# Moving the Winograd weight sums Q2 and Q4 of both FFNs from the Vector engine to GpSimd

A Trainium2 kernel in raw Bass, reviewed for correctness before it was run.

## The reference

~~~python
import jax, jax.numpy as jnp
from jax import lax
import numpy as np
D_MODEL = 1024
BATCH = 1
SEQ = 512
DEPTH = 1
DEC_BATCH = 8
DEC_SEQ = 8
PAST_LEN = 4096
PAGE_SIZE = 128
MIX_WIDTH = D_MODEL
SGU_WIDTH = MIX_WIDTH // 2
CONV_WIDTH = MIX_WIDTH - SGU_WIDTH
SGU_HEADS = 4
SGU_HEAD_DIM = SGU_WIDTH // SGU_HEADS
CHUNK = 128
CONV_K = 31
MEM_TOKENS = 256
X_HEADS = 4
X_HEAD_DIM = D_MODEL // X_HEADS
FFN_DIM = 4 * D_MODEL
IN_COLS = 2 * SGU_WIDTH + 2 * CONV_WIDTH
EPS = 1e-6
kernel_name = 'hymba_sgu_conformer_macaron_decoder_step'
def rms_norm(x, g):
    xf = x.astype(jnp.float32)
    y = xf * lax.rsqrt(jnp.mean(xf * xf, axis=-1, keepdims=True) + EPS)
    return (y * g.astype(jnp.float32)).astype(x.dtype)
def layer_norm(x, g, b):
    xf = x.astype(jnp.float32)
    mu = jnp.mean(xf, axis=-1, keepdims=True)
    xc = xf - mu
    y = xc * lax.rsqrt(jnp.mean(xc * xc, axis=-1, keepdims=True) + EPS)
    return (y * g.astype(jnp.float32) + b.astype(jnp.float32)).astype(x.dtype)
def macaron_ffn(x, g_pre, w_gate, w_up, w_down, g_post):
    n = rms_norm(x, g_pre)
    f = (jax.nn.silu(n @ w_gate) * (n @ w_up)) @ w_down
    return x + 0.5 * rms_norm(f, g_post)
def spatial_gate(u, v, w_s, b_s):
    bsz, L, _ = v.shape
    n_chunks = -(-L // CHUNK)
    pad = n_chunks * CHUNK - L
    vp = jnp.pad(v, ((0, 0), (0, pad), (0, 0))).reshape(bsz, n_chunks, CHUNK, SGU_HEADS, SGU_HEAD_DIM)
    causal = jnp.tril(jnp.ones((CHUNK, CHUNK), dtype=bool))
    ws = jnp.where(causal, w_s, jnp.zeros_like(w_s))
    s = jnp.einsum('hij,bnjhd->bnihd', ws, vp) + b_s.T[:, :, None]
    s = s.reshape(bsz, n_chunks * CHUNK, SGU_WIDTH)[:, :L]
    return u * s
def causal_dwconv(a, left, w, b):
    full = jnp.concatenate([left, a], axis=1)
    y = lax.conv_general_dilated(full, w[:, None, :], window_strides=(1,), padding='VALID',
                                 dimension_numbers=('NWC', 'WIO', 'NWC'),
                                 feature_group_count=a.shape[-1])
    return y + b, full[:, -(CONV_K - 1):]
def token_mixing(h, conv_left, g_pre, w_in, sgu_ln_g, sgu_ln_b, w_s, b_s,
                 conv_w, conv_b, conv_ln_g, conv_ln_b, w_out, g_post):
    n = rms_norm(h, g_pre)
    z = n @ w_in
    u, v, a, gate = jnp.split(z, [SGU_WIDTH, 2 * SGU_WIDTH, 2 * SGU_WIDTH + CONV_WIDTH], axis=-1)
    v = layer_norm(v, sgu_ln_g, sgu_ln_b)
    out_a = spatial_gate(u, v, w_s, b_s)
    glu = a * jax.nn.sigmoid(gate)
    c, conv_state = causal_dwconv(glu, conv_left, conv_w, conv_b)
    out_b = jax.nn.silu(layer_norm(c, conv_ln_g, conv_ln_b))
    o = jnp.concatenate([out_a, out_b], axis=-1) @ w_out
    L = v.shape[1]
    rows = L - ((L - 1) // CHUNK) * CHUNK
    return h + rms_norm(o, g_post), conv_state, v[:, L - rows:]
def memory_kv(mem, g_mem, w_k, w_v):
    bsz, m, _ = mem.shape
    mn = rms_norm(mem, g_mem)
    k = (mn @ w_k).reshape(bsz, m, X_HEADS, X_HEAD_DIM)
    v = (mn @ w_v).reshape(bsz, m, X_HEADS, X_HEAD_DIM)
    return k, v
def cross_attend(h, k, v, g_pre, w_q, w_o, g_post):
    bsz, L, _ = h.shape
    n = rms_norm(h, g_pre)
    q = (n @ w_q).reshape(bsz, L, X_HEADS, X_HEAD_DIM)
    s = jnp.einsum('blhd,bmhd->bhlm', q, k).astype(jnp.float32) * (X_HEAD_DIM ** -0.5)
    p = jax.nn.softmax(s, axis=-1).astype(v.dtype)
    o = jnp.einsum('bhlm,bmhd->blhd', p, v).reshape(bsz, L, X_HEADS * X_HEAD_DIM)
    return h + rms_norm(o @ w_o, g_post)
def setup_inputs(seed: int = 0) -> dict:
    key = jax.random.key(seed)
    ks = iter(jax.random.split(key, 48))
    def nrm(shape, scale):
        return jax.random.normal(next(ks), shape, jnp.float32) * scale
    def gain(shape):
        return 1.0 + nrm(shape, 0.02)
    L = DEPTH
    d = D_MODEL
    return {
        'x_prompt': nrm((BATCH, SEQ, d), 1.0),
        'x_sample': nrm((DEC_BATCH, DEC_SEQ, d), 1.0),
        'mem_prompt': nrm((BATCH, MEM_TOKENS, d), 1.0),
        'cache_mem_k': nrm((L, DEC_BATCH, MEM_TOKENS, X_HEADS, X_HEAD_DIM), 1.0),
        'cache_mem_v': nrm((L, DEC_BATCH, MEM_TOKENS, X_HEADS, X_HEAD_DIM), 1.0),
        'state_conv': nrm((L, DEC_BATCH, CONV_K - 1, CONV_WIDTH), 0.5),
        'ffn1_g_pre': gain((L, d)),
        'ffn1_w_gate': nrm((L, d, FFN_DIM), d ** -0.5),
        'ffn1_w_up': nrm((L, d, FFN_DIM), d ** -0.5),
        'ffn1_w_down': nrm((L, FFN_DIM, d), FFN_DIM ** -0.5),
        'ffn1_g_post': gain((L, d)),
        'mix_g_pre': gain((L, d)),
        'mix_w_in': nrm((L, d, IN_COLS), d ** -0.5),
        'sgu_ln_g': gain((L, SGU_WIDTH)),
        'sgu_ln_b': nrm((L, SGU_WIDTH), 0.02),
        'sgu_w_s': nrm((L, SGU_HEADS, CHUNK, CHUNK), CHUNK ** -0.5),
        'sgu_b_s': 1.0 + nrm((L, SGU_HEADS, CHUNK), 0.02),
        'conv_w': nrm((L, CONV_K, CONV_WIDTH), CONV_K ** -0.5),
        'conv_b': nrm((L, CONV_WIDTH), 0.02),
        'conv_ln_g': gain((L, CONV_WIDTH)),
        'conv_ln_b': nrm((L, CONV_WIDTH), 0.02),
        'mix_w_out': nrm((L, MIX_WIDTH, d), MIX_WIDTH ** -0.5),
        'mix_g_post': gain((L, d)),
        'mem_g': gain((L, d)),
        'xattn_g_pre': gain((L, d)),
        'xattn_w_q': nrm((L, d, X_HEADS * X_HEAD_DIM), d ** -0.5),
        'xattn_w_k': nrm((L, d, X_HEADS * X_HEAD_DIM), d ** -0.5),
        'xattn_w_v': nrm((L, d, X_HEADS * X_HEAD_DIM), d ** -0.5),
        'xattn_w_o': nrm((L, X_HEADS * X_HEAD_DIM, d), (X_HEADS * X_HEAD_DIM) ** -0.5),
        'xattn_g_post': gain((L, d)),
        'ffn2_g_pre': gain((L, d)),
        'ffn2_w_gate': nrm((L, d, FFN_DIM), d ** -0.5),
        'ffn2_w_up': nrm((L, d, FFN_DIM), d ** -0.5),
        'ffn2_w_down': nrm((L, FFN_DIM, d), FFN_DIM ** -0.5),
        'ffn2_g_post': gain((L, d)),
    }
def reference(x_prompt, x_sample, mem_prompt, cache_mem_k, cache_mem_v, state_conv,
              ffn1_g_pre, ffn1_w_gate, ffn1_w_up, ffn1_w_down, ffn1_g_post,
              mix_g_pre, mix_w_in, sgu_ln_g, sgu_ln_b, sgu_w_s, sgu_b_s,
              conv_w, conv_b, conv_ln_g, conv_ln_b, mix_w_out, mix_g_post,
              mem_g, xattn_g_pre, xattn_w_q, xattn_w_k, xattn_w_v, xattn_w_o, xattn_g_post,
              ffn2_g_pre, ffn2_w_gate, ffn2_w_up, ffn2_w_down, ffn2_g_post):
    def run_layer(x, conv_left, mem_k, mem_v, l):
        h = macaron_ffn(x, ffn1_g_pre[l], ffn1_w_gate[l], ffn1_w_up[l], ffn1_w_down[l], ffn1_g_post[l])
        h, conv_state, chunk_v = token_mixing(
            h, conv_left, mix_g_pre[l], mix_w_in[l], sgu_ln_g[l], sgu_ln_b[l], sgu_w_s[l], sgu_b_s[l],
            conv_w[l], conv_b[l], conv_ln_g[l], conv_ln_b[l], mix_w_out[l], mix_g_post[l])
        h = cross_attend(h, mem_k, mem_v, xattn_g_pre[l], xattn_w_q[l], xattn_w_o[l], xattn_g_post[l])
        h = macaron_ffn(h, ffn2_g_pre[l], ffn2_w_gate[l], ffn2_w_up[l], ffn2_w_down[l], ffn2_g_post[l])
        return h, conv_state, chunk_v
    hp, hs = x_prompt, x_sample
    mk_p, mv_p, cs_p, cs_s, cv_p, cv_s = [], [], [], [], [], []
    for l in range(DEPTH):
        k_p, v_p = memory_kv(mem_prompt, mem_g[l], xattn_w_k[l], xattn_w_v[l])
        left_p = jnp.zeros((hp.shape[0], CONV_K - 1, CONV_WIDTH), hp.dtype)
        hp, conv_p, chunk_p = run_layer(hp, left_p, k_p, v_p, l)
        hs, conv_s, chunk_s = run_layer(hs, state_conv[l], cache_mem_k[l], cache_mem_v[l], l)
        mk_p.append(k_p)
        mv_p.append(v_p)
        cs_p.append(conv_p)
        cs_s.append(conv_s)
        cv_p.append(chunk_p)
        cv_s.append(chunk_s)
    return (hp, hs, jnp.stack(mk_p), jnp.stack(mv_p), jnp.stack(cs_p), jnp.stack(cs_s),
            jnp.stack(cv_p), jnp.stack(cv_s))
_drawn_inputs = setup_inputs
def setup_inputs(seed=0):
    import zlib
    import numpy as np
    out = dict(_drawn_inputs(seed))
    spreads = {}
    factors = {'ffn1_g_pre': 3.885,
     'ffn1_g_post': 5.909,
     'sgu_ln_g': 8.091,
     'sgu_ln_b': 8.57,
     'sgu_b_s': 4.702,
     'conv_b': 4.197,
     'conv_ln_g': 7.084,
     'conv_ln_b': 8.0,
     'mix_g_post': 4.064,
     'mem_g': 2.911,
     'xattn_g_pre': 4.992,
     'xattn_g_post': 18.973,
     'ffn2_g_pre': 28.985,
     'ffn2_g_post': 47.087}
    for name, (base, spread) in spreads.items():
        noise = np.random.default_rng([zlib.crc32(name.encode()), seed]).standard_normal(out[name].shape)
        drawn = base * np.exp(spread * noise) if base else spread * noise
        out[name] = __import__('jax').numpy.asarray(drawn.astype(out[name].dtype))
    for name, factor in factors.items():
        out[name] = (out[name] * factor).astype(out[name].dtype)
    return out
~~~

## The kernel before

This version passed the check below.

Parts that the change does not touch are left out, as marked.

~~~python
from contextlib import ExitStack
import concourse.bass as bass
from concourse import mybir
F32 = mybir.dt.float32
F32R = mybir.dt.float32r
ACT = mybir.ActivationFunctionType
ALU = mybir.AluOpType
AX_X = mybir.AxisListType.X
ds = bass.ds
PARTS = 2
PDT = F32R
PRODUCTS = [(0, 0), (0, 1), (1, 0)]
P = 128
D = 1024
KT = D // P
FFN = 4096
SEQ = 512
NB = 8
DEC = 8
T = SEQ + NB * DEC
HALF = T // 2
BLOCKS = FFN // D
MEM = 256
MT = MEM // P
HEADS = 4
SGW = 512
CW = 512
CT = CW // P
TAPS = 31
LEFT = TAPS - 1
GLU_S = LEFT + SEQ
GLU_W = GLU_S + NB * (LEFT + DEC)
EPS = 1e-6
TT = 5
JOBS_PER_BLOCK = 3 * KT
SLABS_PER_BLOCK = JOBS_PER_BLOCK // 2
GROUPS = 8
KH = KT // 2
RAW = 2
# ... lines 40 to 101 left out
def build(nc, a, out):
# ... lines 103 to 112 left out
    with ctx:
        def sb(name, shape, dt=F32):
            return ctx.enter_context(nc.sbuf_tensor(name, shape, dt))
        def views(name, *tiles):
            size = 0
            found = {}
            for group in tiles:
                used = 0
                with ExitStack() as inner:
                    for n, shape, dt in group:
                        found[n] = inner.enter_context(nc.sbuf_tensor(n, shape, dt))
# ... lines 124 to 130 left out
        def sem(name):
            return ctx.enter_context(nc.semaphore(name))
# ... lines 133 to 181 left out
        slots = [ctx.enter_context(nc.psum_tensor(f"slot{i}", [P, 2, 512], F32)) for i in range(4)]
# ... lines 183 to 185 left out
        STAGE = {"ffn1": 0, "ffn2": 1}
# ... lines 187 to 193 left out
        ROOTS = {"plain": (1.0, 0), "half": (4.0, 1), "query": (float(D // HEADS), 2)}
        GAINS = ["ffn1_g_pre", "ffn1_g_post", "mix_g_pre", "mix_g_post", "mem_g", "xattn_g_pre",
# ... lines 196 to 215 left out
        a11_hi, q13_hi, q2_hi, a2_hi, q4_hi = (sem(x) for x in ("a11_hi", "q13_hi", "q2_hi", "a2_hi", "q4_hi"))
        a11_lo, q13_lo, q2_lo, a2_lo, q4_lo = (sem(x) for x in ("a11_lo", "q13_lo", "q2_lo", "a2_lo", "q4_lo"))
        q13_sum, q2_sum, q4_sum = (sem(x) for x in ("q13_sum", "q2_sum", "q4_sum"))
        p1_done, p5_done, p6_done, p2_done, p7_done, p4_done = (sem(f"p{i}_done") for i in (1, 5, 6, 2, 7, 4))
        p1_copied, p6_copied, p7_copied, c22_done = (sem(x) for x in ("p1_copied", "p6_copied", "p7_copied", "c22_done"))
# ... lines 221 to 231 left out
        PER_NORM = {"squared": KT, "recip": 1, "summed": 3, "hi": KT, "ready": KT, "scaled": KT, "done": KT}
# ... lines 233 to 274 left out
        VECTORS = ([(8 * k, 8, a[name].rearrange("l (t p) -> (l t) p", p=P)) for k, name in enumerate(GAINS)]
# ... lines 276 to 287 left out
        KV = [j for name, count in (("k0", 2), ("k2", 2), ("k4", 4), ("v0", 6), ("v6", 2))
# ... lines 289 to 291 left out
        WINOGRAD = [pl.base[name][0] + b * JOBS_PER_BLOCK + i for name in ("ffn1", "ffn2") for b in range(BLOCKS)
                    for i in range(0 if b else GROUPS, 2 * GROUPS)]
        def prepared(J):
            return J - sum(j < J for j in KV) - sum(j < J for j in WINOGRAD)
# ... lines 296 to 300 left out
        def two_behind(J):
# ... lines 302 to 304 left out
            return J
        def group_slab(name, g):
            return pl.base[name][0] // 2 + g + (SLABS_PER_BLOCK - GROUPS if g >= GROUPS else 0)
        def group_use(name, g):
            return pl.base[name][1] + 2 * g
        def group_count(name, g, b):
            return 28 * STAGE[name] - 4 + g + 1 + b * GROUPS
        def pair_count(name, g, b):
            return 14 * STAGE[name] - 2 + g // 2 + 1 + b * (GROUPS // 2)
        def a11_of(s):
            return raw[:, s % RAW, k1, 0:P]
        def a12_of(s):
            return raw[:, s % RAW, k2, 0:P]
        def a2_of(s):
# ... lines 319 to 325 left out
        def _(sp):
# ... lines 327 to 341 left out
            def load_ffn(name):
# ... lines 343 to 348 left out
                def down_slabs(b):
                    for i in range(4):
                        src = down[:, ds(b, 1), :, 256 * i:256 * i + 256].rearrange("p o t c -> p (o t) c")
                        if i < RAW:
                            load_after_group(s0 + 8 + i, src, name, GROUPS - RAW + i, b)
                        else:
                            load_slab(s0 + 8 + i, src, b)
                for g in range(4 + RAW):
                    load_slab(s0 + g, gate_up(0, g))
                for g in range(4 + RAW, GROUPS):
                    load_after_group(s0 + g, gate_up(0, g), name, g - RAW, 0)
                down_slabs(0)
                with sp.Fori(1, BLOCKS) as b:
                    for g in range(RAW):
                        sp.wait_ge(wlo, prepared(2 * (s0 + 10 + g)) + 2 - KT + b * KT)
                        sp.dma_start(raw[:, (s0 + g) % RAW], gate_up(b, g)).then_inc(loaded[(s0 + g) % RAW], 16)
                    for g in range(RAW, GROUPS):
                        load_after_group(s0 + g, gate_up(b, g), name, g - RAW, b)
                    down_slabs(b)
                if name == "ffn1":
                    sp.wait_ge(job_done, pl.base[name][0] + BLOCKS * JOBS_PER_BLOCK - KT + 1)
                    sp.dma_start(memraw[:, :, :], a["mem_prompt"].rearrange("b (t p) d -> p (b t) d", p=P))\
                        .then_inc(ld_mem, 16)
# ... lines 372 to 375 left out
            sp.wait_ge(ld_small, 16 * 6)
            load_ffn("ffn1")
            load_static("glu0", 28)
            load_ffn("ffn2")
            for i in range(4):
                sp.wait_ge(y_out_a, i + 1)
# ... lines 382 to 393 left out
            sp.wait_ge(v_stored, 16)
        @block.gpsimd
        def _(pool):
            nc.gpsimd.memset(epst[:, 1:2], 4.0 * EPS).then_inc(eps_set, 1)
            nc.gpsimd.memset(epst[:, 2:3], EPS * (D // HEADS)).then_inc(eps_set, 1)
            nc.gpsimd.memset(epst[:, 0:1], EPS).then_inc(eps_set, 1)
            nc.gpsimd.memset(ident[:, :], 0.0).then_inc(id_set, 1)
            nc.gpsimd.memset(ones[:, :], 1.0).then_inc(const_set, 1)
            pool.wait_ge(id_set, 1)
            nc.gpsimd.affine_select(out=ident[:, :], in_=ident[:, :], compare_op=ALU.not_equal, fill=1.0, base=0,
                                    pattern=[[-1, P]], channel_multiplier=1).then_inc(id_set, 1)
            for row, rows, src in VECTORS[6:]:
                pool.dma_start(graw[row:row + rows, :], src).then_inc(ld_rest, 16)
            pool.dma_start(cwraw[:, :], a["conv_w"].rearrange("l k c -> (l k) c")).then_inc(ld_cw, 16)
            pool.dma_start(bsb[:, :, :], a["sgu_b_s"].partition_broadcast(P).rearrange("p l h i -> p (l h) i")).then_inc(ld_bs, 16)
            nc.gpsimd.memset(bd[:, :, :], 0.0).then_inc(bd_zero, 1)
            wait_freed(pool, "spatial")
            nc.gpsimd.affine_select(out=wsT[:, :, :], in_=wsT[:, :, :], compare_op=ALU.is_ge, fill=0.0, base=0,
                                    pattern=[[0, 4], [1, P]], channel_multiplier=-1).then_inc(masked, 1)
            pool.wait_ge(masked, 1)
            pool.wait_ge(bd_zero, 1)
            for b in range(NB):
                o = slice(b * DEC, (b + 1) * DEC)
                pool.dma_start(bd[o, :, o], wsT[0:DEC, :, 0:DEC]).then_inc(ld_bd, 16)
            pool.wait_ge(job_done, pl.base["glu0"][0] - KT + 1)
            nc.gpsimd.memset(glu[:, :, 0:LEFT], 0.0).then_inc(glu_zero, 1)
            pool.wait_ge(job_done, pl.base["glu0"][0])
            pool.dma_start(straw[:, :, :], a["state_conv"].rearrange("l (g b) k c -> (b k) (l g) c", g=2)).then_inc(ld_st, 16)
            pool.dma_start(lng[:, :], a["sgu_ln_g"].partition_broadcast(P).rearrange("p l c -> p (l c)")).then_inc(ld_ln, 16)
            pool.dma_start(lnb[:, :], a["sgu_ln_b"].partition_broadcast(P).rearrange("p l c -> p (l c)")).then_inc(ld_ln, 16)
            pool.dma_start(cs_s[0, :, 0:LEFT - DEC, :], a["state_conv"][0, :, DEC:LEFT, :]).then_inc(stored, 16)
            pool.wait_ge(ld_ln, 32)
            for i in range(TT):
                m = token_tile(i)[1]
                pool.wait_ge(sv_n, i + 1)
                nc.gpsimd.tensor_tensor(sv[0:m, i], sv[0:m, i], lng[0:m, :], ALU.mult).then_inc(sv_g, 1)
                pool.wait_ge(sv_g, i + 1)
                nc.gpsimd.tensor_tensor(sv[0:m, i], sv[0:m, i], lnb[0:m, :], ALU.add).then_inc(sv_b, 1)
            pool.wait_ge(sv_b, TT)
            pool.dma_start(cv_p[0, 0, :, :], sv[:, 3]).then_inc(stored, 16)
            pool.dma_start(cv_s.rearrange("l b s c -> (l b s) c"), sv[0:NB * DEC, 4]).then_inc(stored, 16)
            for name, dst, rows, done in (("ktok", mem_k_o, ktok, k_stored), ("vtok", mem_v_o, vtok, v_stored)):
                for t in range(MT):
                    wait_freed(pool, f"{name}{t}")
                pool.dma_start(dst.rearrange("l b (t p) h d -> p (l b t) (h d)", p=P), rows[:, :, :]).then_inc(done, 16)
            wait_freed(pool, "glup")
            pool.dma_start(cs_p[0, 0, :, :], osm[64:64 + LEFT, :]).then_inc(stored, 16)
            wait_freed(pool, "glus")
            pool.dma_start(cs_s[0, :, LEFT - DEC:LEFT, :], osm[0:NB * DEC, :]).then_inc(stored, 16)
            pool.wait_ge(stored, 16 * 5)
            for b in range(NB):
                if b < 3:
                    pool.wait_ge(job_done, pl.base["out"][0] + 1)
                elif b == 3:
                    pool.wait_ge(job_done, pl.base["out"][0] + 8)
                else:
                    wait_aux(pool, f"ktb{b - 4}")
                dst = kring[:, b % 4] if b % 4 < 3 else k3[:, :, :]
                pool.dma_start(dst, ck[b].rearrange("(t p) d -> p t d", p=P)).then_inc(ld_k[b % 4], 16)
                if b == 3:
                    nc.gpsimd.memset(qs[:, :, :, :], 0.0).then_inc(qs_zero, 1)
            for b in range(NB):
                if b < 3:
                    wait_aux(pool, f"ktb{4 + b}")
                elif b < 5:
                    wait_aux(pool, f"ss{3 + b}")
                    if b == 4:
                        nc.gpsimd.memset(ps[:, :, :, :, :], 0.0).then_inc(ps_zero, 1)
                else:
                    pool.wait_ge(vs_used, b - 5 + 1)
                dst = vx[:, b - 3] if 3 <= b < 5 else kring[:, b % 5]
                pool.dma_start(dst, cv[b].rearrange("(t p) d -> p t d", p=P)).then_inc(ld_v[b % 5], 16)
        @block.scalar
        def _(act):
            def prepare(J, b=0, products=None):
                if isinstance(b, int):
                    J, b = J + JOBS_PER_BLOCK * b, 0
                if is_kv(J) or J >= pl.jobs:
                    return
                s = J // 2
                act.wait_ge(loaded[s % RAW], 16 * (s // RAW + 1) + b * 16 * SLABS_PER_BLOCK // RAW)
                if products:
                    act.wait_ge(*products)
                elif J >= 2:
                    act.wait_ge(job_done, two_before(J) + 1 + b * JOBS_PER_BLOCK)
                nc.scalar.activation(wp[:, J % 2, 0], raw[:, s % RAW, :, (J % 2) * P:(J % 2 + 1) * P], ACT.Copy)\
                    .then_inc(whi, 1)
            def copy_job(name, i, dst, cols=None):
                J, u = pl.base[name][0] + i, pl.base[name][1] + i
                if not is_kv(J):
                    prepare(two_behind(J))
                elif name == "v6":
                    prepare(J + 2)
                act.wait_ge(job_done, J + 1)
                src = slot(u)[:, 0, 0:cols] if cols else slot(u)[:, :, 0:HALF]
                free(nc.scalar.activation(dst if cols else halves(dst), src, ACT.Copy), u)
            def square(name, t, src):
# ... lines 491 to 515 left out
            def gates(name, i, func, ahead=False):
                J, u = pl.base[name][0] + i, pl.base[name][1] + i
                for e in range(2):
                    if e or not ahead:
                        prepare(J + e + 2)
                    wait_use_freed(act, u + e)
                    nc.scalar.activation(sil[:, e], sil[:, e], func).then_inc(gate_out, 1)
            def ffn(name, post, beside=None):
                J0, u0 = pl.base[name]
                def b_high(dst, src):
# ... lines 526 to 552 left out
                def slab_in(g, b):
                    s = group_slab(name, g)
                    act.wait_ge(loaded[s % RAW], 16 * (s // RAW + 1) + b * 16 * SLABS_PER_BLOCK // RAW)
                    return s
                def high_a11(g, b):
                    nc.scalar.activation(wu[:, P1, 0], a11_of(slab_in(g, b)), ACT.Copy).then_inc(a11_hi, 1)
                def high_q13(g, b):
                    act.wait_ge(q13_sum, group_count(name, g, b))
                    nc.scalar.activation(wu[:, P5:P7 + 1:P7 - P5, 0], q13[:, :, :, :], ACT.Copy).then_inc(q13_hi, 1)
                def high_q2(g, b):
                    act.wait_ge(q2_sum, group_count(name, g, b))
                    nc.scalar.activation(wu[:, P6, 0], a11_of(group_slab(name, g)), ACT.Copy).then_inc(q2_hi, 1)
                def high_a2(g, b):
                    nc.scalar.activation(wu[:, P2:P4 + 1:P4 - P2, 0], a2_of(group_slab(name, g)), ACT.Copy).then_inc(a2_hi, 1)
                def high_q4(g, b):
                    act.wait_ge(q4_sum, group_count(name, g, b))
                    nc.scalar.activation(wu[:, P3, 0], a11_of(group_slab(name, g)), ACT.Copy).then_inc(q4_hi, 1)
                def copy_p1(g, b):
                    act.wait_ge(p1_done, group_count(name, g, b))
# ... lines 572 to 614 left out
                def groups(g0, b):
                    for g in range(g0, GROUPS):
                        last, after_up = g == GROUPS - 1, g % 2 == 0 and g > g0
                        if last:
                            prepare(J0 + 16, b, (p5_done, group_count(name, g, b)))
                        copy_p6(g, b)
                        if g % 2:
                            silu_rest(g - 1, b)
                        elif after_up:
                            high_first(g - 1, b)
                        if last:
                            prepare(J0 + 17, b, (p2_done, group_count(name, g, b)))
                        else:
                            high_q2(g + 1, b)
                        copy_p7(g, b)
                        if not last:
                            act.wait_ge(p7_done, group_count(name, g, b))
                            high_q13(g + 1, b)
                            wait_c11(g, b)
                            copy_p1(g + 1, b)
                        if after_up:
                            high_second(g - 1, b)
                        if not last:
                            act.wait_ge(p4_done, group_count(name, g, b))
                            high_a2(g + 1, b)
                        if g % 2 == 0:
                            silu_c21(g, b)
                        if g + 2 < GROUPS:
                            act.wait_ge(p1_done, group_count(name, g + 1, b))
                            high_a11(g + 2, b)
                        if not last:
                            act.wait_ge(job_done, J0 + 2 * g + 2 + b * JOBS_PER_BLOCK)
                            high_q4(g + 1, b)
                    high_first(GROUPS - 1, b)
                    high_second(GROUPS - 1, b)
                def down(b):
                    for i in range(KT - 2):
                        prepare(J0 + 16 + i + 2, b)
                    start_groups(GROUPS, b, J0 + 23 + b * JOBS_PER_BLOCK, J0 + 24 + b * JOBS_PER_BLOCK)
                def third_tile():
                    wait_use_freed(act, u0 + 6)
# ... lines 656 to 663 left out
                down(0)
                with act.Fori(1, BLOCKS - 1) as b:
                    groups(0, b)
                    down(b)
                groups(0, BLOCKS - 1)
                for i in range(KT):
                    prepare(J0 + 16 + i + 2, BLOCKS - 1)
                    wait_use_freed(act, u0 + (BLOCKS - 1) * JOBS_PER_BLOCK + 16 + i)
                    square(post, i, f[:, i])
                    if i == 0:
# ... lines 674 to 869 left out
            project("o", "post3")
            pre_norm("post3", "pre4", "ffn2_g_pre", "ffn2", dst=mid)
            ffn("ffn2", "post4")
            for i in range(4):
                act.wait_ge(y_turned, i + 1)
# ... lines 875 to 881 left out
        def _(dve):
            V = nc.vector
# ... lines 884 to 892 left out
            def add_square(name, t):
# ... lines 894 to 896 left out
                if t > 1:
                    dve.wait_ge(*normed_to(name, "added", t - 1))
                V.tensor_tensor(acc[:, :], sq[:, 0] if t == 1 else acc[:, :], sq[:, t % 2], ALU.add)\
                    .then_inc(sums[name]["added"], 1)
            def reciprocal(name):
# ... lines 902 to 904 left out
            def low_part(pre, g, t, dst=n):
# ... lines 906 to 908 left out
                if t % 2:
                    dve.wait_ge(*normed_to(pre, "squared", t + 1))
                    if t > 1:
                        dve.wait_ge(*normed_to(pre, "summed", t // 2))
                    V.tensor_tensor(acc[:, :], sq[:, 0], sq[:, 1], ALU.add).then_inc(sums[pre]["added"], 1)
            def post_norm(post, g, pre=None, gpre=None, dst=n):
                reciprocal(post)
                for t in range(KT + 2):
# ... lines 917 to 919 left out
                    if 1 <= t <= KT:
                        dve.wait_ge(*normed_to(post, "scaled", t))
                        V.tensor_tensor(h[:, t - 1], h[:, t - 1], f[:, t - 1], ALU.add).then_inc(sums[post]["done"], 1)
                    if pre and t >= 2:
                        low_part(pre, gpre, t - 2, dst)
# ... lines 925 to 933 left out
            def ffn(name, post, g_pre, beside=None):
# ... lines 935 to 944 left out
                def first_pair():
                    if name == "ffn1":
                        for aux_name in ("gains", "convw", "spatial"):
                            wait_freed(dve, aux_name)
# ... lines 949 to 970 left out
                    dve.wait_ge(b_lo, 8 * STAGE[name] + 4)
                    V.tensor_tensor(B11, B11, B12, ALU.subtract).then_inc(turned_b, 1)
                    dve.wait_ge(turned_b, base + 1)
                    V.tensor_tensor(B12, B22, B12, ALU.subtract).then_inc(turned_b, 1)
                    dve.wait_ge(turned_b, base + 2)
                    V.scalar_tensor_tensor(out=B22, in0=B11, scalar=-1.0, in1=B22, op0=ALU.mult, op1=ALU.subtract)\
                        .then_inc(turned_b, 1)
                    dve.wait_ge(turned_b, base + 3)
                    V.scalar_tensor_tensor(out=B21, in0=B22, scalar=-1.0, in1=B21, op0=ALU.mult, op1=ALU.subtract)\
                        .then_inc(turned_b, 1)
                    b_low(4, nb[:, P5], B11)
                    prepare(J0 + 6)
                    b_low(5, nb[:, P7], B12)
                    prepare(J0 + 7)
                    b_low(6, nb[:, P6], B22)
                    dve.wait_ge(turned_b, base + 4)
                    b_low(7, nb[:, P4], B21)
                def slab_in(g, b):
                    s = group_slab(name, g)
                    dve.wait_ge(loaded[s % RAW], 16 * (s // RAW + 1) + b * 16 * SLABS_PER_BLOCK // RAW)
                    return s
                def sum_q13(g, b):
                    s = slab_in(g, b)
                    V.tensor_tensor(q13[:, :, :, :], a22_and_a11(s), a21_twice(s), ALU.add).then_inc(q13_sum, 1)
                def sum_q2(g, b):
                    s = group_slab(name, g)
                    dve.wait_ge(a11_lo, group_count(name, g, b))
                    dve.wait_ge(q13_sum, group_count(name, g, b))
                    V.tensor_tensor(a11_of(s), a11_of(s), q13[:, 0], ALU.add).then_inc(q2_sum, 1)
                def sum_q4(g, b):
                    s = group_slab(name, g)
                    dve.wait_ge(q2_lo, group_count(name, g, b))
                    V.tensor_tensor(a11_of(s), a12_of(s), a11_of(s), ALU.add).then_inc(q4_sum, 1)
                def low_a11(g, b):
                    dve.wait_ge(a11_hi, group_count(name, g, b))
                    V.tensor_tensor(wu[:, P1, 1], a11_of(group_slab(name, g)), wu[:, P1, 0].bitcast(F32), ALU.subtract)\
                        .then_inc(a11_lo, 1)
                def low_q13(g, b):
                    dve.wait_ge(q13_hi, group_count(name, g, b))
                    V.tensor_tensor(wu[:, P5:P7 + 1:P7 - P5, 1], q13[:, :, :, :], wu[:, P5:P7 + 1:P7 - P5, 0].bitcast(F32),
                                    ALU.subtract).then_inc(q13_lo, 1)
                def low_q2(g, b):
                    dve.wait_ge(q2_hi, group_count(name, g, b))
                    V.tensor_tensor(wu[:, P6, 1], a11_of(group_slab(name, g)), wu[:, P6, 0].bitcast(F32), ALU.subtract)\
                        .then_inc(q2_lo, 1)
                def low_a2(g, b):
                    dve.wait_ge(a2_hi, group_count(name, g, b))
                    V.tensor_tensor(wu[:, P2:P4 + 1:P4 - P2, 1], a2_of(group_slab(name, g)),
                                    wu[:, P2:P4 + 1:P4 - P2, 0].bitcast(F32), ALU.subtract).then_inc(a2_lo, 1)
                def low_q4(g, b):
                    dve.wait_ge(q4_hi, group_count(name, g, b))
                    V.tensor_tensor(wu[:, P3, 1], a11_of(group_slab(name, g)), wu[:, P3, 0].bitcast(F32), ALU.subtract)\
                        .then_inc(q4_lo, 1)
                def c_of(g):
                    return up_c if g % 2 else gate_c
                def take_c11(g, b):
                    u = group_use(name, g)
                    dve.wait_ge(p1_copied, group_count(name, g, b))
                    dve.wait_ge(p2_done, group_count(name, g, b))
                    free(V.tensor_tensor(c_of(g)[:, 0, t1], slot(u + 1)[:, 0, 0:HALF], part1, ALU.add), u + 1)
                def take_c22(g, b):
                    dve.wait_ge(p7_copied, group_count(name, g, b))
                    dve.wait_ge(p5_done, group_count(name, g, b))
                    V.tensor_tensor(c_of(g)[:, 1, t2], slot(group_use(name, g))[:, 1, 0:HALF], part7, ALU.add)\
                        .then_inc(c22_done, 1)
                def take_c12(g, b):
                    u = group_use(name, g)
                    dve.wait_ge(p6_copied, group_count(name, g, b))
                    dve.wait_ge(job_done, J0 + 2 * g + 2 + b * JOBS_PER_BLOCK)
                    free(V.tensor_tensor(c_of(g)[:, 0, t2], slot(u)[:, 1, 0:HALF], part6[g % 2], ALU.add), u)
                def multiply_c21(g, b):
                    dve.wait_ge(c21_silu, pair_count(name, g, b))
                    dve.wait_ge(p4_done, group_count(name, g, b))
                    V.scalar_tensor_tensor(out=up_c[:, 1, t1], in0=slot(group_use(name, g))[:, 0, 0:HALF], scalar=-1.0,
                                           in1=gate_c[:, 1, t1], op0=ALU.mult, op1=ALU.mult).then_inc(c21_mul, 1)
                def multiply_first(g, b):
                    u = group_use(name, g)
                    dve.wait_ge(c11_silu, pair_count(name, g, b))
                    dve.wait_ge(slot_free[u % 4], u // 4 + 1 + 6 * b)
                    V.tensor_tensor(up_c[:, 0], up_c[:, 0], gate_c[:, 0], ALU.mult).then_inc(c11_mul, 1)
                def multiply_c22(g, b):
                    dve.wait_ge(c22_silu, pair_count(name, g, b))
                    dve.wait_ge(c22_done, group_count(name, g, b))
                    dve.wait_ge(c21_mul, pair_count(name, g, b))
                    V.scalar_tensor_tensor(out=up_c[:, 1, t2], in0=up_c[:, 1, t2], scalar=-1.0, in1=gate_c[:, 1, t2],
                                           op0=ALU.mult, op1=ALU.mult).then_inc(c22_mul, 1)
                def lows(g, b):
                    for e in range(2):
                        tile = g - 1 + e
                        dve.wait_ge(mid_hi, HI0[name] + tile + 1 + b * KT)
                        V.tensor_tensor(mid[:, 1, tile], up_c[:, e], mid[:, 0, tile].bitcast(F32), ALU.subtract)\
                            .then_inc(mid_ready, 1)
                def start_groups(g, b, seventh, eighth):
                    sum_q13(g, b)
                    seventh()
                    low_a11(g, b)
                    low_q13(g, b)
                    sum_q2(g, b)
                    low_q2(g, b)
                    eighth()
                    low_a2(g, b)
                    sum_q4(g, b)
                    low_a11(g + 1, b)
                    low_q4(g, b)
                def groups(g0, b):
                    for g in range(g0, GROUPS):
                        last, after_up = g == GROUPS - 1, g % 2 == 0 and g > g0
                        if last:
                            prepare(J0 + 16, b)
                        else:
                            sum_q13(g + 1, b)
                        if after_up:
                            multiply_first(g - 1, b)
                        if not last:
                            sum_q2(g + 1, b)
                        if after_up:
                            multiply_c22(g - 1, b)
                        if not last:
                            low_q2(g + 1, b)
                        if after_up:
                            dve.wait_ge(c11_mul, pair_count(name, g - 1, b))
                            dve.wait_ge(c22_mul, pair_count(name, g - 1, b))
                        take_c11(g, b)
                        if last:
                            prepare(J0 + 17, b)
                        take_c22(g, b)
                        if not last:
                            low_q13(g + 1, b)
                        if after_up:
                            lows(g - 1, b)
                        if not last:
                            low_a2(g + 1, b)
                            sum_q4(g + 1, b)
                        if g + 2 < GROUPS:
                            low_a11(g + 2, b)
                        if g % 2:
                            multiply_c21(g, b)
                        take_c12(g, b)
                        if not last:
                            low_q4(g + 1, b)
                    multiply_first(GROUPS - 1, b)
                    multiply_c22(GROUPS - 1, b)
                    lows(GROUPS - 1, b)
                def take_down(i, b):
                    J, u = J0 + 16 + i, u0 + 16 + i
                    dve.wait_ge(job_done, J + 1 + b * JOBS_PER_BLOCK)
                    if isinstance(b, int) and b == 0:
                        dve.wait_ge(b_lo, 8 * (STAGE[name] + 1))
                        free(V.tensor_copy(halves(f[:, i]), slot(u)[:, :, 0:HALF]), u)
                    else:
                        dve.wait_ge(mid_ready, MID0[name] + KT + b * KT)
                        free(V.tensor_tensor(halves(f[:, i]), slot(u)[:, :, 0:HALF], halves(f[:, i]), ALU.add), u)
                def down(b):
                    for i in range(KT - 2):
                        take_down(i, b)
                        prepare(J0 + 16 + i + 2, b)
                    start_groups(GROUPS, b, lambda: take_down(KT - 2, b), lambda: take_down(KT - 1, b))
                def third_tile():
                    wait_use_freed(dve, u0 + 4)
# ... lines 1130 to 1141 left out
                down(0)
                with dve.Fori(1, BLOCKS - 1) as b:
                    groups(0, b)
                    down(b)
                last = BLOCKS - 1
                groups(0, last)
                for i in range(KT):
                    take_down(i, last)
                    prepare(J0 + 16 + i + 2, last)
                    add_square(post, i)
                    if beside and i == 5:
# ... lines 1153 to 1160 left out
            for t in range(KT):
                if t in (0, 3):
                    prepare(t // 3)
                low_part("pre1", "ffn1_g_pre", t, mid)
            pre_sum("pre1", "ffn1")
            def memory_rows():
                dve.wait_ge(mem_rt, 1)
                V.reciprocal(mss, mss).then_inc(mem_rs, 1)
                dve.wait_ge(mem_rs, 1)
                for t in range(MT):
                    V.tensor_scalar(memraw[:, t], memraw[:, t], mss[:, t:t + 1], None, ALU.mult).then_inc(mem_n, 1)
            ffn("ffn1", "post1", "ffn1_g_pre", memory_rows)
            post_norm("post1", "ffn1_g_post", "pre2", "mix_g_pre")
            pre_sum("pre2", "glu0")
# ... lines 1175 to 1192 left out
            def scale_gates(g):
                for e in range(2):
                    scale_gate(f"glu{g}", e)
            def conv(ct, beside, first=0, last=TAPS):
                wait_use_freed(dve, pl.base[f"glu{ct // 2}"][1] + 2 + ct % 2)
                samples = glu[:, ct, GLU_S:GLU_W].rearrange("p (b k) -> p b k", b=NB)
                for k in range(first, last):
                    for step in beside.get(k, ()):
                        step()
# ... lines 1202 to 1205 left out
                    for e, (dst, src) in enumerate(ps_):
                        if k == 0:
                            V.tensor_scalar(dst, src, w, convb[ct], ALU.mult, ALU.add).then_inc(conv_step, 1)
                        else:
                            dve.wait_ge(conv_step, done - 2 + e + 1)
                            V.scalar_tensor_tensor(out=dst, in0=src, scalar=w, in1=dst, op0=ALU.mult, op1=ALU.add)\
                                .then_inc(conv_step, 1)
            def after(name, i=0):
# ... lines 1214 to 1252 left out
            for t in range(CT):
                ins = V.scalar_tensor_tensor(out=halves(f[:, 4 + t]), in0=aux("cmean")[:, :, 0:HALF], scalar=-1.0 / CW,
                                             in1=halves(f[:, 4 + t]), op0=ALU.mult, op1=ALU.add)
                if t < CT - 1:
                    ins.then_inc(cc_ready, 1)
# ... lines 1258 to 1263 left out
            for t in range(4):
# ... lines 1265 to 1268 left out
                V.tensor_tensor(s[:, 0:SEQ].rearrange("p (c i) -> p c i", c=4), aux(f"sg{t}")[:, 0, :].rearrange("p (c i) -> p c i", c=4),
                                bsb[:, t:t + 1, :].to_broadcast([P, 4, P]), ALU.add)
                free_aux(V.tensor_tensor(s[:, SEQ:T].rearrange("p (b i) -> p b i", b=NB),
                                         aux(f"sg{t}")[:, 1, 0:NB * DEC].rearrange("p (b i) -> p b i", b=NB),
                                         bsb[:, t:t + 1, 0:DEC].to_broadcast([P, NB, DEC]), ALU.add), f"sg{t}")
                wait_freed(dve, f"sg{t}")
                V.tensor_tensor(s, s, f[:, t], ALU.mult).then_inc(gated, 1)
# ... lines 1276 to 1359 left out
        def _(pe):
# ... lines 1361 to 1420 left out
            def jobs_normed(name, pre, count, src=n):
# ... lines 1422 to 1437 left out
                for i in range(2, count):
                    job(name, i, half_of(src))
            def ffn(name, pre):
                J0, u0 = pl.base[name]
                def operand(xi, kt, half):
# ... lines 1443 to 1461 left out
                def p1(g, b, first):
                    wait_slot(pe, group_use(name, g), 6 * b)
                    if not first and g % 2 == 0:
                        pe.wait_ge(c21_silu, pair_count(name, g - 2, b))
                    pe.wait_ge(a11_lo, group_count(name, g, b))
                    product(P1, x_bank(g), True, [p1_done])
                def p5(g, b):
                    pe.wait_ge(q13_lo, group_count(name, g, b))
                    product(P5, z_bank(g), True, [p5_done])
                def p6(g, b):
                    pe.wait_ge(p1_copied, group_count(name, g, b))
                    pe.wait_ge(q2_lo, group_count(name, g, b))
                    product(P6, x_bank(g), False, [p6_done])
                def p2(g, b):
# ... lines 1476 to 1701 left out
_INS = ["x_prompt", "x_sample", "mem_prompt", "cache_mem_k", "cache_mem_v", "state_conv",
# ... lines 1703 to 1707 left out
_OUTS = [(1, 512, 1024), (8, 8, 1024), (1, 1, 256, 4, 256), (1, 1, 256, 4, 256), (1, 1, 30, 512), (1, 8, 30, 512),
         (1, 1, 128, 512), (1, 8, 8, 512)]
def kernel(**inputs):
# ... lines 1711 to 1716 left out
    for name in _INS:
        x = _np.ascontiguousarray(inputs[name])
        arrays[f"in_{name}_dram"] = x
        aps[name] = nc.dram_tensor(f"in_{name}_dram", x.shape, _mybir.dt.from_np(x.dtype), kind="ExternalInput").ap()
    outs = [nc.dram_tensor(f"out_{i}_dram", shape, _mybir.dt.float32, kind="ExternalOutput").ap()
# ... lines 1722 to 1726 left out
~~~

## The change

The Vector engine carries most of the work in the Winograd groups of the two FFNs, while GpSimd is idle there. The change takes the two in-place weight sums, A11 + Q and A12 + Q2, out of the Vector stream and runs them in a GpSimd routine for all 28 groups of each FFN. The existing semaphores `a11_lo`, `q13_sum`, `q2_lo`, `q2_sum` and `q4_sum` carry the handoff. The ScalarE high parts and the Vector low parts keep their waits.

~~~diff
--- before.py
+++ after.py
@@ -414,8 +414,22 @@
             pool.wait_ge(bd_zero, 1)
             for b in range(NB):
                 o = slice(b * DEC, (b + 1) * DEC)
                 pool.dma_start(bd[o, :, o], wsT[0:DEC, :, 0:DEC]).then_inc(ld_bd, 16)
+            def ffn(name):
+                def add_weights(g, b):
+                    s = group_slab(name, g)
+                    pool.wait_ge(a11_lo, group_count(name, g, b))
+                    pool.wait_ge(q13_sum, group_count(name, g, b))
+                    nc.gpsimd.tensor_tensor(a11_of(s), a11_of(s), q13[:, 0], ALU.add).then_inc(q2_sum, 1)
+                    pool.wait_ge(q2_lo, group_count(name, g, b))
+                    nc.gpsimd.tensor_tensor(a11_of(s), a12_of(s), a11_of(s), ALU.add).then_inc(q4_sum, 1)
+                for g in range(4, GROUPS):
+                    add_weights(g, 0)
+                with pool.Fori(1, BLOCKS) as b:
+                    for g in range(GROUPS):
+                        add_weights(g, b)
+            ffn("ffn1")
             pool.wait_ge(job_done, pl.base["glu0"][0] - KT + 1)
             nc.gpsimd.memset(glu[:, :, 0:LEFT], 0.0).then_inc(glu_zero, 1)
             pool.wait_ge(job_done, pl.base["glu0"][0])
             pool.dma_start(straw[:, :, :], a["state_conv"].rearrange("l (g b) k c -> (b k) (l g) c", g=2)).then_inc(ld_st, 16)
@@ -462,8 +476,9 @@
                 else:
                     pool.wait_ge(vs_used, b - 5 + 1)
                 dst = vx[:, b - 3] if 3 <= b < 5 else kring[:, b % 5]
                 pool.dma_start(dst, cv[b].rearrange("(t p) d -> p t d", p=P)).then_inc(ld_v[b % 5], 16)
+            ffn("ffn2")
         @block.scalar
         def _(act):
             def prepare(J, b=0, products=None):
                 if isinstance(b, int):
@@ -991,17 +1006,8 @@
                     return s
                 def sum_q13(g, b):
                     s = slab_in(g, b)
                     V.tensor_tensor(q13[:, :, :, :], a22_and_a11(s), a21_twice(s), ALU.add).then_inc(q13_sum, 1)
-                def sum_q2(g, b):
-                    s = group_slab(name, g)
-                    dve.wait_ge(a11_lo, group_count(name, g, b))
-                    dve.wait_ge(q13_sum, group_count(name, g, b))
-                    V.tensor_tensor(a11_of(s), a11_of(s), q13[:, 0], ALU.add).then_inc(q2_sum, 1)
-                def sum_q4(g, b):
-                    s = group_slab(name, g)
-                    dve.wait_ge(q2_lo, group_count(name, g, b))
-                    V.tensor_tensor(a11_of(s), a12_of(s), a11_of(s), ALU.add).then_inc(q4_sum, 1)
                 def low_a11(g, b):
                     dve.wait_ge(a11_hi, group_count(name, g, b))
                     V.tensor_tensor(wu[:, P1, 1], a11_of(group_slab(name, g)), wu[:, P1, 0].bitcast(F32), ALU.subtract)\
                         .then_inc(a11_lo, 1)
@@ -1064,13 +1070,11 @@
                     sum_q13(g, b)
                     seventh()
                     low_a11(g, b)
                     low_q13(g, b)
-                    sum_q2(g, b)
                     low_q2(g, b)
                     eighth()
                     low_a2(g, b)
-                    sum_q4(g, b)
                     low_a11(g + 1, b)
                     low_q4(g, b)
                 def groups(g0, b):
                     for g in range(g0, GROUPS):
@@ -1080,10 +1084,8 @@
                         else:
                             sum_q13(g + 1, b)
                         if after_up:
                             multiply_first(g - 1, b)
-                        if not last:
-                            sum_q2(g + 1, b)
                         if after_up:
                             multiply_c22(g - 1, b)
                         if not last:
                             low_q2(g + 1, b)
@@ -1099,9 +1101,8 @@
                         if after_up:
                             lows(g - 1, b)
                         if not last:
                             low_a2(g + 1, b)
-                            sum_q4(g + 1, b)
                         if g + 2 < GROUPS:
                             low_a11(g + 2, b)
                         if g % 2:
                             multiply_c21(g, b)
~~~

## The check

The check is the build for the chip, then a run in the instruction-level simulator with its race detector on. The run must end, and the outputs must be finite and agree with the reference within bounds. The ways it can end:

A. it passes
B. a data race: two accesses to the same memory (SBUF, PSUM or DRAM) that nothing orders, a PSUM bank conflict among them
C. a semaphore race: a wait that different increments can meet, or an increment or clear that is not ordered with a wait and can change what the wait sees
D. deadlock or hang: instructions wait on each other for ever, whether the build finds the cycle, the simulator stops, or the run times out
E. NaN or inf turns up in an output or on the way
F. wrong values: finite, but they differ from the reference by more than the check allows
G. a read of memory that was never written or still holds another tile's data, or an access out of bounds
H. the build refuses the kernel: no space, an operand or instruction that the hardware rules do not allow, or a check of the builder such as low-precision accumulation
I. the chip stops the program with an error

## The review, before the run

**Counts.** GpSimd runs groups 4..7 at b=0 and 0..7 at b=1..3, which is 28 per FFN. `group_count` starts at 1 for (4, 0) and ends at 28 for (7, 3); ffn2 runs from 29 to 56. Each sum still increments its semaphore once, from one engine. The Vector's `start_groups(GROUPS, b)` gives the same number and slab parity as group 0 of b+1, because 12 slabs per block is even. Safe.

**Deadlock.** GpSimd needs `a11_lo(g)`, `q13_sum(g)` and then `q2_lo(g)`. In the Vector stream these all precede `low_q4(g)`, the first Vector wait that needs the Q4 sum. `ffn("ffn1")` sits after the `bd` loads and before the wait for `glu0`'s predecessors. The last value load before `ffn("ffn2")` waits for `vs_used` 3, which belongs to attention. No cycle found.

**raw A11, across engines.** Its original value is read by `high_a11`, `low_a11` and `sum_q13`. `a11_lo` covers the first two and `q13_sum` the third. Q2 is read by `high_q2` and `low_q2`, and `q2_lo` covers both. Q4 reaches `low_q4` through `q4_sum` and `q4_hi`. The slab's arrival reaches GpSimd through `q13_sum`, since `slab_in` waited for it.

**a2_of against Q4.** `low_a2` and `high_a2` may now overlap the Q4 write. They read A12 and A22, disjoint from A11, so only a detector working on bounding ranges would object. The strided `wu` writes beside other products suggest exact ranges.

**q13, GpSimd against Vector.** `sum_q13(g+1)` overwrites what `add_weights(g)` reads. The Vector passed `low_q2(g)`, which waits for `q2_hi(g)` and so for `q2_sum(g)`. Ordered.

**q13, Vector against itself (least trusted).** `low_q13(g)` reads all of `q13`, and `sum_q13(g+1)` writes it.

- Before, `sum_q4(g)` ran on the Vector after `low_q13(g)`. Its increment went through `high_q4` to `q4_hi(g)`, and `low_q4(g)` waited for that before `sum_q13(g+1)`. That closed the read.
- Now Q4 comes from GpSimd, released by `q2_lo(g)`. In `groups`, `low_q2(g+1, b)` stands before `low_q13(g+1, b)`, so `q4_hi` no longer proves that `low_q13` is done.
- The other Vector waits in between are `mid_hi`, `a2_hi(g)`, `a11_hi(g+1)`, `c21_silu`, `p4_done(g-1)`, `p6_copied(g-1)`, `job_done` of group g-1 and `loaded` for slab g+1. That slab follows group g-1. None shows a path from `q13_lo(g)` or a later Vector increment.
- A P5(g) issued before group g-1's last product would restore the path; that tensor order is not shown.
- `start_groups` is fine, because there `low_q13` precedes `low_q2`. The first exposed pair is `low_q13(5)` against `sum_q13(6)` in ffn1's block 0.

The Trainium skill's page "VectorE: DVE Perf Modes" says the drain between Vector instructions does not by itself make a same-engine read-after-write safe. This pair is write-after-read, and an in-order engine would probably give right values. The detector may be stricter.

The code waits on its own semaphores for pure write-after-read elsewhere. One case is `turned_b, base + 1` before overwriting `B12`. Others are `c11_mul` and `c22_mul` before `take_c11`, and `a11_lo` and `q2_lo` in the removed functions. That suggests such pairs are checked. `sum_q13` has no wait for `q13_lo`.

**Other lost Vector order.** `lows` reading `up_c` before the next odd `take_c11` should be closed through `a2_lo` and `p2_done`. `multiply_first` keeps its `slot_free` wait.

**Build and numerics.** GpSimd gets SBUF-only fp32 adds of matching [128, 4, 128] shape, in the same operand order. `a11_of`, `a12_of`, `q13` and the count helpers are shared. No new memory or semaphore is needed.

A 42%, B 47%, C 2%, D 3%, E 1%, F 2%, G 1%, H 2%, I 0%

Forecast: B

## The result

The version failed with a data race.

~~~text
RaceCondition: Single-core race (core 0)
WRITE(q13) without proper synchronization with prior op READ(q13) which is DVE instruction #67, but this WRITE is only synchronized with DVE instructions through #66.
Prior Instruction I-2882 : DVE TensorTensor wait:S[q13_hi]>=2 out=[dt.float32r@wu_set+1536:[[7168, 128], [3072, 2], [1, 512]]] in=[dt.float32@q13_set:[[1024, 128], [1, 1024]], dt.float32@wu_set+1024:[[7168, 128], [3072, 2], [1, 512]]] op=AluOpType.subtract  update:S[q13_lo]++1
Current Instruction I-2893 : DVE TensorTensor wait:S[loaded0]>=64 out=[dt.float32@q13_set:[[1024, 128], [1, 1024]]] in=[dt.float32@raw_set+128:[[4096, 128], [896, 2], [256, 4], [1, 128]], dt.float32@raw_set+1152:[[4096, 128], [0, 2], [256, 4], [1, 128]]] op=AluOpType.add  update:S[q13_sum]++1
~~~

## The repair

A later version passed the same check. Against the failing version:

~~~diff
--- before.py
+++ after.py
@@ -1000,18 +1000,21 @@
                     b_low(6, nb[:, P6], B22)
                     dve.wait_ge(turned_b, base + 4)
                     b_low(7, nb[:, P4], B21)
                 def slab_in(g, b):
                     s = group_slab(name, g)
                     dve.wait_ge(loaded[s % RAW], 16 * (s // RAW + 1) + b * 16 * SLABS_PER_BLOCK // RAW)
                     return s
                 def sum_q13(g, b):
                     s = slab_in(g, b)
+                    if not (name == "ffn1" and g == 4 and isinstance(b, int) and b == 0):
+                        dve.wait_ge(q2_sum, group_count(name, g - 1, b))
+                        dve.wait_ge(q13_lo, group_count(name, g - 1, b))
                     V.tensor_tensor(q13[:, :, :, :], a22_and_a11(s), a21_twice(s), ALU.add).then_inc(q13_sum, 1)
                 def low_a11(g, b):
                     dve.wait_ge(a11_hi, group_count(name, g, b))
                     V.tensor_tensor(wu[:, P1, 1], a11_of(group_slab(name, g)), wu[:, P1, 0].bitcast(F32), ALU.subtract)\
                         .then_inc(a11_lo, 1)
                 def low_q13(g, b):
                     dve.wait_ge(q13_hi, group_count(name, g, b))
                     V.tensor_tensor(wu[:, P5:P7 + 1:P7 - P5, 1], q13[:, :, :, :], wu[:, P5:P7 + 1:P7 - P5, 0].bitcast(F32),
                                     ALU.subtract).then_inc(q13_lo, 1)
~~~

## Why

The fault is an ordering that was lost on the Vector engine between a read and a later write of `q13`.

**Locating the pair.**
- The prior instruction waits for `q13_hi` >= 2. With `group_count` for ffn1, 0 - 4 + g + 1 = 2 gives g = 5 in block 0. It is `low_q13(5, 0)`, which reads all of `q13`.
- The current instruction waits for `loaded0` >= 64. From `16 * (s // RAW + 1)` = 64 with `RAW` = 2 and s even, s = 6. That slab is group 6 of ffn1's block 0, so the instruction is `sum_q13(6, 0)`, which overwrites `q13`.

**Order as printed.** The trip g = 4 of `groups` emits `sum_q13(5)`, `low_q2(5)`, `take_c11(4)`, `take_c22(4)`, `low_q13(5)`, `low_a2(5)`, `low_a11(6)`, `take_c12(4)` and `low_q4(5)`. The trip g = 5 begins with `sum_q13(6)`. The message says that this write is ordered only after Vector instruction #66, and the read is #67. Program order on the engine does not count for the detector. A path must leave the engine at `low_q13(5)` or later and come back through a wait.

**Before the change.** `sum_q4(5)` stood after `low_q13(5)` and `low_a2(5)` on the Vector engine. Its increment of `q4_sum` released `high_q4(5)`, which incremented `q4_hi`, and `low_q4(5)` waited for that. So by the time of `sum_q13(6)` the engine had waited on something that followed the read. No line spells this protection out; it came from the place of `sum_q4` in the stream.

**After the change.** GpSimd increments `q4_sum` after `pool.wait_ge(q2_lo, group_count(name, g, b))`. The Vector engine raises `q2_lo` in `low_q2(5)`, which stands before `low_q13(5)`. The chain through `q4_sum` and `q4_hi` now leaves the Vector engine at `low_q2(5)`, before the read. The other waits between the pair are `a2_hi`, `a11_hi`, `p6_copied` and `job_done` of group 4, and `loaded` for slab 6. The message shows that none of them reaches #67. Which of them reaches #66 is not settled, because much of the PE stream is left out.

**The repair.** This line in `sum_q13` removes the reported race:

`dve.wait_ge(q13_lo, group_count(name, g - 1, b))`

`low_q13` of the previous group raises `q13_lo` when it completes, so the write can no longer start before that read is finished. That is a real order, so it cures the race rather than hiding it. The counts fit: `sum_q13(6, 0)` now waits for 2, and ffn2's first sum waits for 28 - 4 + 3 + 1 = 28, the last count of ffn1.

The condition around the waits exempts the very first sum, which has no predecessor and whose count would be 0. It has nothing to do with the race.

The other added line, `dve.wait_ge(q2_sum, group_count(name, g - 1, b))`, guards GpSimd's read of `q13`. The message does not concern that read. In the printed code it is already ordered: `low_q2` waits for `q2_hi`, and `high_q2` waits for `q2_sum`. The line is therefore probably redundant. Only the whole repair was run, so the `q13_lo` wait without it is not run.

The run stopped at its first race. How many later pairs were also exposed is not settled. The passing repair shows only that nothing else fails once both waits stand before every later sum.

## On a chip

Probably only the checker objects: the Trainium skill's "VectorE: DVE Perf Modes" page describes a drain between Vector instructions, and one intervening Vector instruction removed the stale read-after-write measured there. Here the pair is a write-after-read with four Vector instructions between as printed. The page measures no write-after-read between two instructions, so this is an inference, and no chip run is shown.

## The review in hindsight

The review was right, down to the pair: "The first exposed pair is `low_q13(5)` against `sum_q13(6)` in ffn1's block 0." The message's semaphore values decode to exactly these two.

The deciding step was to ask what each removed Vector instruction had been proving by its position. The review found that `sum_q4(g)` followed `low_q13(g)`, while its replacement is released by `q2_lo(g)`, and that `low_q2(g+1, b)` stands before `low_q13(g+1, b)`. It then went through the remaining waits and found no path.

It also inferred from waits such as `turned_b, base + 1` before overwriting `B12` that same-engine write-after-read pairs are checked. The run confirmed that. The 42% kept for a pass fits two doubts it left open: whether the detector checks such pairs, and a `P5` issued before the previous group's last product, where the PE lines that would decide it are left out. No real flaw shows.

## What to carry to other kernels

When an instruction moves to another engine, its semaphore may keep the same name and count and yet prove less. Here its increment used to imply, as the detector counts it, that the earlier Vector instructions were done. For each buffer the old engine reads and later overwrites, trace whether some wait still returns from the read or from a later compute instruction of that engine. The detector here does not take program order on the Vector engine as ordering, so a write-after-read there needs a semaphore path, such as a wait on the reader's own completion count, or an explicit drain.
